# A change to a kernel

A Trainium2 kernel in Tile. Each change is traced through the code before it is run; then its result is given, and at the end why.

## The inputs

From the reference program:

~~~python
D_MODEL = 1024
BATCH = 1
SEQ = 256
DEPTH = 2
GRID_W = 64
CTX_LEN = 256
NA_HEAD_DIM = 64
NA_HEADS = D_MODEL // NA_HEAD_DIM
NA_WIDTH = NA_HEADS * NA_HEAD_DIM
NA_ROWS = 8
NA_COLS = 16
NA_QBLOCK = 128
SSM_HEAD_DIM = 64
SSM_INNER = D_MODEL
SSM_HEADS = SSM_INNER // SSM_HEAD_DIM
SSM_GROUPS = 4
SSM_STATE = 128
SSM_CONV = 5
SSM_CHUNK = 128
SSM_CONV_DIM = SSM_INNER + 2 * SSM_GROUPS * SSM_STATE
EVEN_IN = 3 * NA_WIDTH + SSM_INNER + SSM_CONV_DIM + 2 * SSM_HEADS
EVEN_MIX = NA_WIDTH + SSM_INNER
SC_WIDTH = D_MODEL
SC_CONV = 3
FFN_DIM = 256 * ((8 * D_MODEL // 3 + 255) // 256)
N_EXPERTS = 8
TOP_K = 2
EXPERT_DIM = 7 * D_MODEL // 2
MOE_BLOCK = 128
N_EVEN = (DEPTH + 1) // 2
N_ODD = DEPTH // 2
DEEPNORM_ALPHA = (2 * DEPTH) ** 0.25
DEEPNORM_BETA = (8 * DEPTH) ** -0.25
LN_EPS = 1e-5
RMS_EPS = 1e-5
kernel_name = 'hybrid_natten_ssd_shortconv_moe'
~~~

The reference program's inputs, by name, type and shape:

~~~text
x: float32 [1, 256, 1024]
c: float32 [1, 1024]
ctx: float32 [1, 256, 1024]
c_ctx: float32 [1024]
ada_w: float32 [2, 1024, 6144]
ada_b: float32 [2, 6144]
ln_g: float32 [2, 2, 1024]
ln_b: float32 [2, 2, 1024]
even_w_in: float32 [1, 1024, 6176]
na_rpb: float32 [1, 16, 15, 31]
ssm_conv_w: float32 [1, 5, 2048]
ssm_conv_b: float32 [1, 2048]
ssm_dt_bias: float32 [1, 2, 16]
ssm_a_log: float32 [1, 2, 16]
ssm_d: float32 [1, 16]
ssm_norm_w: float32 [1, 1024]
even_w_out: float32 [1, 2048, 1024]
ffn_w1: float32 [1, 1024, 2816]
ffn_w3: float32 [1, 1024, 2816]
ffn_w2: float32 [1, 2816, 1024]
sc_w_in: float32 [1, 1024, 3072]
sc_conv_w: float32 [1, 3, 1024]
sc_w_out: float32 [1, 1024, 1024]
moe_router: float32 [1, 1024, 8]
moe_w1: float32 [1, 8, 1024, 3584]
moe_w3: float32 [1, 8, 1024, 3584]
moe_w2: float32 [1, 8, 3584, 1024]
~~~

## The kernel

This version passes the check below. Parts that the changes do not touch are left out, as marked.

~~~python
from itertools import islice
import concourse.bass as bass
import concourse.tile as tile
from concourse import mybir
from concourse.masks import make_identity
F32 = mybir.dt.float32
F32R = mybir.dt.float32r
I32 = mybir.dt.int32
U32 = mybir.dt.uint32
AF = mybir.ActivationFunctionType
OP = mybir.AluOpType
AX = mybir.AxisListType
PSUM = bass.MemoryType.PSUM
DRAM = bass.MemoryType.DRAM
P = 128
D = 1024
KT = D // P
T = 256
NTT = T // P
GW = 64
ROWS = T // GW
HD = 64
HEADS = 16
NKR, NKC = 8, 16
GROUPS, HG = 4, 4
CHUNK = 128
FFN = 2816
NF = FFN // P
NE = 8
ED = 3584
NEF = ED // P
CAP = 128
ALPHA = 4 ** 0.25
EPS = 1e-5
NEG = -1e30
SPAN = 5 * 31 + GW
RAW = 2048
NRAW, MORE = 3, 6
NHI, NLO, MOREHI = 4, 4, 2
LATE = 4
EARLY = 4
RATE = 2
REST = 3
ONACT = ((0, 1), (1, 1))
LEFT = 4
X32 = 2
WIDE2 = 1
CHUNKS = ((0, 1024), (1024, 1024), (2048, 1024), (3072, 512))
class Kernel:
    def __init__(self, tc, io, out):
        self.tc, self.nc, self.io, self.out = tc, tc.nc, io, out
        self.pools = {}
    def pool(self, name, bufs=1, **kw):
        if "space" not in kw:
            kw.setdefault("side", "left")
            kw["reuse_waits"] = "tile"
        p = self.pools[name] = self.tc.tile_pool(name=name, bufs=bufs, **kw)
        return p.__enter__()
    def close(self, *names):
        for n in names:
            self.pools.pop(n).__exit__(None, None, None)
    def pad(self, pool, n):
        self.nc.vector.memset(pool.tile([P, n // 4], F32, name=f"pad{n}", bufs=1)[:, 0:1], 0.0)
    def acc(self, name="acc"):
        return self.ps.tile([P, 512], F32, name=name, tag="acc", bufs=4)
    def tmp(self, name="tmp"):
        return self.ps.tile([P, 512], F32, name=name, tag="tmp", bufs=3)
    def split(self, hi, lo, src, eng=None, heng=None):
        nc = self.nc
        if heng is None:
            self.high = nc.scalar.copy(hi, src)
        else:
            heng.tensor_copy(hi, src)
        return (eng or nc.vector).tensor_tensor(lo, src, hi.bitcast(F32), op=OP.subtract)
    def mm3(self, out, ah, al, bh, bl, start, stop):
        mm = self.nc.tensor.matmul
        mm(out, ah, bh, start=start, stop=False)
        mm(out, ah, bl, start=False, stop=False)
        mm(out, al, bh, start=False, stop=stop)
    def background(self, tasks, every):
        self.tasks, self.every, self.loads = tasks, every, 0
    def step(self):
        while self.tasks:
            if next(self.tasks[0], None) is not None:
                return
            self.tasks.pop(0)
    def drain(self):
        self.inside = True
        while self.tasks:
            self.step()
        self.inside = False
    def raw_tile(self):
        pool = next(self.special, None)
        if pool is None:
            pool = self.raws[self.nraw % len(self.raws)]
            self.nraw += 1
        return pool.tile([P, RAW], F32, name="wraw")
    def raw(self, src, kk, cols):
        r = self.raw_tile()
        if not self.inside:
            self.loads += 1
            if self.loads % self.every == 0:
                self.inside = True
                self.step()
                self.inside = False
        v = r[:, :kk * cols].rearrange("p (k c) -> p k c", k=kk)
        self.nc.sync.dma_start(v, src)
        return v
    def behind(self, later, ins):
        self.tc.add_manual_dep(later.ins, ins.ins.name, mybir.DependencyInfo(
            mybir.DependencyClass.NoSync, mybir.DependencyReason.DATA), reason="order")
    def pinned(self, ins):
        return self.tc.keep_in_program_order(ins)
    def granule(self, v):
        n, c = v.shape[1], v.shape[2]
        h = self.his[self.ngran % len(self.his)].tile([P, 1024], F32R, name="whi")
        l = self.wlo.tile([P, 1024], F32R, name="wlo")
        h, l = [t[:, :n * c].rearrange("p (k c) -> p k c", k=n) for t in (h, l)]
        self.ngran += 1
        low = self.split(h, l, v)
        if self.high_fence:
            self.behind(self.high, self.high_fence)
        if self.fences:
            self.behind(low, self.fences.pop(0))
        return h, l
    def by_feature(self, w, c0, cols, first=None):
        ahead = list(first or ())
        for c in range(c0, c0 + cols, 256):
            v = ahead.pop(0) if ahead else self.raw(w[:, :, c:c + 256], KT, 256)
            for f in range(2):
                yield self.granule(v[:, :, f * P:(f + 1) * P])
    def by_k(self, w, kk, cols, last=0):
        g = 1024 // cols
        ks = list(range(0, kk - last, RAW // cols)) + list(range(kk - last, kk + 1))
        for k0, k1 in zip(ks, ks[1:]):
            m = k1 - k0
            v = self.raw(w[:, k0:k0 + m, :], m, cols)
            for k in range(0, m, g):
                h, l = self.granule(v[:, k:k + g, :])
                for i in range(g):
                    yield k0 + k + i, h[:, i, :], l[:, i, :]
    def kpn(self, w):
        return w.rearrange("(k p) n -> p k n", p=P)
    def constants(self):
# ... lines 145 to 148 left out
        self.ident = c.tile([P, P], F32, name="ident")
        make_identity(nc, self.ident)
        self.ones = self.work.tile([P, P], F32, name="ones", bufs=1)
        nc.vector.memset(self.ones, 1.0)
        self.eps = c.tile([P, 1], F32, name="eps")
        nc.vector.memset(self.eps, EPS)
        self.ada_memory(self.work, 512)
        self.ada_bank = lambda: self.ps.tile([P, 512], F32, name="pa", tag="ada", bufs=1)
        crow = self.work.tile([16, P], F32, name="crow", bufs=1)
# ... lines 158 to 161 left out
        self.csil = c.tile([P, KT, 32], F32, name="csil")
        nc.vector.memset(self.csil, 0.0)
        nc.scalar.activation(self.csil[:, :, 0:2], pt[:, 0:16].rearrange("p (r k) -> p k r", r=2), AF.Silu)
        self.modT = [c.tile([P, 2, 48], F32, name=f"modT{i}") for i in range(2)]
    def vector_rows(self):
# ... lines 167 to 176 left out
        for s in self.vec_sets:
            rows = self.tok.tile([P, P], F32, name="vrows", bufs=2)
# ... lines 179 to 183 left out
    def vectors(self):
        nc, c = self.nc, self.const
        self.vecT = {}
        for i, (s, rows) in enumerate(zip(self.vec_sets, self.vec_rows)):
# ... lines 188 to 190 left out
            t = c.tile([P, n], F32, name=f"vecT{i}")
# ... lines 192 to 196 left out
    def ada(self, layer, m0, n, gates=(), cols=True, pin=False):
        nc, io = self.nc, self.io
        c0, c = m0 * D, n * D // 4
# ... lines 200 to 226 left out
        if gates:
            flat = self.dram.tile([4, c], F32, name=f"gates{layer}{m0}")
# ... lines 229 to 232 left out
    def steps(self, task, n):
        self.inside = True
        for _ in range(n):
            next(task)
        self.inside = False
    def ada_memory(self, pool, c):
        self.ada_bias = pool.tile([P, c], F32, name="ada_bias", bufs=1)
        self.nc.gpsimd.memset(self.ada_bias, 0.0)
        self.ada_rows = pool.tile([P, c], F32, name="ada_rows", bufs=1)
    def first_bias(self):
        self.fbias = self.tok.tile([P, 4, P], F32, name="fbias", bufs=1)
        self.nc.gpsimd.memset(self.fbias, 0.0)
        bv = self.io["ada_b"][0:1, 0:2048].rearrange("a (m q j c) -> (a m) j q c", m=2, q=4, j=2)
        for m in range(2):
            for r in range(2):
                self.nc.scalar.dma_start(self.fbias[64 * m + r:64 * m + r + 33:32], bv[m])
    def first_modulation(self, quarter):
# ... lines 250 to 262 left out
        rows = self.tok.tile([P, P], F32, name="frows", bufs=2)
# ... lines 264 to 268 left out
        mv = self.modT[0][:, :, 0:16].rearrange("p r (m k) -> p r m k", m=2)[:, :, :, h]
# ... lines 270 to 272 left out
    def even_inputs(self, quarter):
        nc = self.nc
        for k in range(2 * quarter, 2 * quarter + 2):
# ... lines 276 to 279 left out
            u = self.work.tile([P, 512], F32, name="u32", bufs=2)
# ... lines 281 to 284 left out
            self.first_high.append(self.high)
    def proj_T(self, out, w, uh, ul, n, ks=range(KT)):
        for k in ks:
            self.mm3(out[:, :n], w[0][:, k], w[1][:, k], uh[:, k, :n], ul[:, k, :n], k == 0, k == KT - 1)
        return out[:, :n]
    def proj_tok(self, w, c0, n):
        accs = [self.acc("pK") for _ in range(n // 2)]
        ks = list(self.by_k(w[:, :, c0:c0 + 256], KT, 256))
        for i in range(n):
            for k, wh, wl in ks:
                s = slice(i * P, (i + 1) * P)
                self.mm3(accs[i // 2][:, (i % 2) * 256:(i % 2 + 1) * 256], self.uh[:, k, s], self.ul[:, k, s], wh, wl,
                         k == 0, k == KT - 1)
        return [a.rearrange("p (i c) -> p i c", i=2) for a in accs]
    def conv_silu(self, p, f, ns, dst):
        nc = self.nc
        ci = self.cvp.tile([P, 2, T + 4], F32, name="ci", bufs=2)
# ... lines 302 to 304 left out
        cv = self.cvp.tile([P, 2, T], F32, name="cv", bufs=2)
# ... lines 306 to 312 left out
    def xbc_start(self, quarter):
        for wt, p in self.xbc_first:
            self.proj_T(p, wt, self.uh, self.ul, 2 * T, range(2 * quarter, 2 * quarter + 2))
    def xbc(self):
        nc = self.nc
        for blk in range(4):
            for f in range(4):
# ... lines 320 to 328 left out
                xs = self.cvp.tile([P, 2, T], F32, name="xs", bufs=2)
# ... lines 330 to 342 left out
    def dts(self):
# ... lines 344 to 346 left out
        wd = sp.tile([P, KT, 32], F32, name="wd")
        nc.gpsimd.dma_start(wd, w[:, :, 6144:6176])
        bias = sp.tile([P, 2], F32, name="dtb")
# ... lines 350 to 359 left out
        d4 = sp.tile([P, 512], F32, name="dt4")
        nc.scalar.copy(d4, p4)
        sel = sp.tile([P, 2, 2, 32], F32, name="dtsel")
# ... lines 363 to 374 left out
        self.other = sp.tile([P, P], F32, name="other")
# ... lines 376 to 380 left out
        x = sp.tile([P, CHUNK], F32, name="dx")
        nc.vector.tensor_scalar(x, p[:, :CHUNK], bias[:, 0:1], None, op0=OP.add)
        self.dtx = sp, x, bias
    def decays(self):
        nc = self.nc
        sp, x, bias = self.dtx
        row = lambda name: sp.tile([P, CHUNK], F32, name=name)
        e, z, s = row("de"), row("dz"), row("ds")
        nc.scalar.activation(e, x, AF.Abs)
        nc.scalar.activation(e, e, AF.Exp, scale=-1.0)
# ... lines 391 to 401 left out
        na = sp.tile([P, 1], F32, name="na")
# ... lines 403 to 409 left out
        self.cumd = self.dram.tile([P, CHUNK], F32, name="cumd")
        nc.gpsimd.dma_start(self.cumd, cum)
        last = sp.tile([P, 2], F32, name="last")
# ... lines 413 to 427 left out
        for j, name in enumerate(("dtc", "cumc", "remc", "farc")):
            t = self.ssd.tile([P, 2, 4, HEADS], F32, name=name)
# ... lines 430 to 437 left out
    def scan_group(self, g):
# ... lines 439 to 441 left out
        for d in range(2):
            t = sp.tile([P, 2, 4, CHUNK], F32, name=f"rb{d}", bufs=2)
# ... lines 444 to 451 left out
        cb = sp.tile([P, 2, T], F32, name="cb", bufs=1)
        nc.scalar.copy(cb, pc.rearrange("p (j i) -> p j i", j=2))
        cbm = sp.tile([P, 2, 2, P], F32, name="cbm", bufs=1)
# ... lines 455 to 458 left out
        for q in range(2):
            xw = sp.tile([P, 2, 4, HD], F32, name="xw", bufs=2)
# ... lines 461 to 467 left out
        S = sp.tile([P, 512], F32, name="S", bufs=1)
        nc.scalar.copy(S, pS)
        py = self.tmp("py")
        for h in range(4):
            col = lambda t, d, q: t[:, d, q, 4 * g + h:4 * g + h + 1]
            E = sp.tile([P, 2, 2, CHUNK], F32, name="E", bufs=2)
# ... lines 474 to 478 left out
            O = sp.tile([P, 2, P], F32, name="O", bufs=2)
            for q in range(2):
                nc.scalar.activation(O[:, q, :], rb[q][:, 1 - q, h, :], AF.Exp, bias=col(self.remc, q, q))
            M = sp.tile([P, 2, 2, P], F32, name="M", bufs=2)
            t = sp.tile([P, 2, P], F32, name="Mt", bufs=2)
# ... lines 484 to 496 left out
        for i in range(2):
# ... lines 498 to 504 left out
            for d in range(2):
                t = sp.tile([P, 4, HD], F32, name="yt", bufs=2)
# ... lines 507 to 510 left out
    def gate_norm(self):
        nc, io, sp = self.nc, self.io, self.scr
        w = self.kpn(io["even_w_in"][0])
        zs = sp.tile([P, 2, D], F32, name="zs")
# ... lines 515 to 517 left out
        ss = sp.tile([P, 2, GROUPS], F32, name="ss")
        for i in range(2):
            for g in range(GROUPS):
                yv = self.y[:, i, g * 256:(g + 1) * 256]
                nc.vector.tensor_mul(yv, yv, zs[:, i, g * 256:(g + 1) * 256])
                sq = sp.tile([P, 256], F32, name="sq", bufs=2)
                nc.scalar.activation(sq, yv, AF.Square, accum_out=ss[:, i, g:g + 1])
        nc.scalar.activation(ss, ss, AF.Sqrt, bias=self.eps, scale=1.0 / 256)
# ... lines 526 to 530 left out
    def turn_state(self, k):
        nc = self.nc
        pt = self.tmp()
        for i in range(2):
            nc.tensor.transpose(pt[:, i * P:(i + 1) * P], self.y[:, i, k * P:(k + 1) * P], self.ident)
        u = self.work.tile([P, 512], F32, name="u32", bufs=2)
        nc.vector.tensor_scalar(u[:, :T], pt[:, :T], self.vecT["norm_w"][:, k:k + 1], None, op0=OP.mult)
        self.split(self.sh[:, k, :], self.sl[:, k, :], u[:, :T])
    def values(self, blk):
        w = self.kpn(self.io["even_w_in"][0])
        c = slice(blk * 256, (blk + 1) * 256)
        for i, p in enumerate(self.proj_tok(w, 2048 + blk * 256, 4)):
            self.nc.scalar.copy(self.vtok[:, 2 * i:2 * i + 2, c], p)
    def attend_in(self, pair, wq, wk):
        nc, at = self.nc, self.att
        q = at.tile([P, T], F32, name="q", bufs=2)
        kk = at.tile([P, 2 * T], F32, name="k", bufs=2)
# ... lines 548 to 552 left out
        bias = at.tile([P, 2, 6, GW], F32, name="bias", bufs=1)
# ... lines 554 to 558 left out
    def bias_rows(self, pair):
        rpb = self.io["na_rpb"]
        rows = self.att.tile([P, 2, 224], F32, name="rows", bufs=2)
        for half in range(2):
            src = bass.AP(tensor=rpb.tensor, offset=rpb.offset + 2 * pair * 465 + (5 - half) * 31 - 48,
                          ap=[[1, GW], [465, 2], [1, SPAN]])
            self.nc.gpsimd.dma_start(rows[half * GW:(half + 1) * GW, :, :SPAN], src)
        return rows
    def attend_scores(self, q, kk, bias):
        nc, at = self.nc, self.att
        es = [None] * 4
        for i in range(2):
# ... lines 571 to 577 left out
            for h, s in enumerate(ss):
                nc.vector.tensor_tensor(s[:, :T], s[:, :T],
                                        bias[:, h, 2 - 2 * i:6 - 2 * i, :].rearrange("p r c -> p (r c)"), op=OP.add)
                m = at.tile([P, 4], F32, name="m", bufs=8)
                nc.vector.tensor_reduce(m[:, 0:1], s, axis=AX.X, op=OP.max, negate=True)
                e = at.tile([P, 512], F32, name="e", bufs=5)
# ... lines 584 to 588 left out
    def attend_out(self, pair, es):
        nc, at = self.nc, self.att
        pT = at.tile([P, 2, 4, T], F32, name="pT", bufs=1)
# ... lines 592 to 598 left out
        po = self.acc("po")
# ... lines 600 to 605 left out
    def attention(self):
        w = self.kpn(self.io["even_w_in"][0])
        wq, wk = self.by_feature(w, 0, D), self.by_feature(w, D, D)
        n = HEADS // 2
        self.rows_ahead = self.bias_rows(0)
        a = self.attend_in(0, wq, wk)
        for p in range(n):
            es = self.attend_scores(*a)
            if p + 1 < n:
                a = self.attend_in(p + 1, wq, wk)
            self.turn_state(p)
            self.attend_out(p, es)
# ... lines 618 to 622 left out
        def part(t, i, h, x):
            ah, al, k, wh, wl = x
            s = slice(i * P, (i + 1) * P)
            self.mm3(accs[i][h], ah[:, k, s], al[:, k, s], wh, wl, t == 0, t == total - 1)
# ... lines 627 to 638 left out
    def out_steps(self, todo, h):
        for ah, al, d, wk, k0, n in todo:
            for k, wh, wl in self.by_k(wk[:, :, h * 512:(h + 1) * 512], n, 512):
                yield ah, al, k + k0 + d, wh, wl
    def rstd(self, st):
        nc = self.nc
        mv = self.small.tile([P, 2], F32, name="mv", bufs=2)
        nc.vector.bn_aggr(mv, st)
        rs = self.small.tile([P, 1], F32, name="rs", bufs=2)
        nc.scalar.activation(rs, mv[:, 1:2], AF.Sqrt, bias=self.eps)
        nc.vector.reciprocal(rs, rs)
        return mv, rs
    def ready(self, func, after):
        t = self.small.tile([P, 1], F32, name="ready", bufs=1)
        self.nc.scalar.activation(t, after, func, bias=self.eps, scale=0.0)
    def residual_norm(self, accs, gate, n, factor):
        nc = self.nc
        sts = [self.small.tile([P, 2, 6], F32, name="st", bufs=2) for _ in range(NTT)]
# ... lines 657 to 663 left out
        for i in range(NTT):
            mv, rs = self.rstd(sts[i])
            nm = self.small.tile([P, 1], F32, name="nm", bufs=2)
# ... lines 667 to 673 left out
    def affine(self, pool, layer, s, nlayer, nsc, nsh):
        nc = self.nc
        li = (layer * 2 + s) * KT
        g, b = self.vecT["ln_g"][:, li:li + KT], self.vecT["ln_b"][:, li:li + KT]
        m = self.modT[nlayer][:, 0, :]
        ab = pool.tile([P, 2, KT], F32, name="ab", bufs=2)
        nc.vector.tensor_scalar_add(ab[:, 0], m[:, nsc * KT:(nsc + 1) * KT], 1.0)
        nc.vector.tensor_mul(ab[:, 1], ab[:, 0], b)
        nc.vector.tensor_add(ab[:, 1], ab[:, 1], m[:, nsh * KT:(nsh + 1) * KT])
        nc.vector.tensor_mul(ab[:, 0], ab[:, 0], g)
        return ab
    def turn(self, n, ab, hi, lo, keep=None):
        nc = self.nc
        for k in range(KT):
# ... lines 688 to 690 left out
            u = keep[:, k, :] if keep is not None else self.work.tile([P, 512], F32, name="u32", bufs=2)[:, :T]
# ... lines 692 to 695 left out
            if hi is not None:
                low = self.split(hi[:, k, :], lo[:, k, :], u)
                if k % 4 == 3:
                    self.fences.append(low)
    def norm_rows(self, layer, s, gb):
        for j, v in enumerate(("ln_g", "ln_b")):
            self.nc.sync.dma_start(gb[:, j, :], self.io[v][layer, s:s + 1, :].rearrange("a d -> (a d)")
                                   .partition_broadcast(P))
        return gb
    def keep_residual(self, n, gb, factor):
        stt = self.nc.vector.scalar_tensor_tensor
        for i in range(NTT):
            for h in range(2):
                c = slice(h * 512, (h + 1) * 512)
                r = self.h[:, i, c]
                self.pinned(stt(r, n[:, i, c], factor, gb[:, 0, c], op0=OP.mult, op1=OP.mult))
                yield
                self.pinned(stt(r, gb[:, 1, c], factor, r, op0=OP.mult, op1=OP.add))
                yield
    def ffn(self, uh, ul, hh, hl, first, later):
        nc, io = self.nc, self.io
        ws = [self.by_feature(self.kpn(io[v][0]), 0, FFN, (t,)) for v, t in zip(("ffn_w1", "ffn_w3"), first)]
        for f in range(NF):
            p = self.acc("pf")
            for j in range(2):
                self.proj_T(p[:, j * T:], next(ws[j]), uh, ul, T)
            s = self.fp.tile([P, T], F32, name="fs", bufs=2)
            nc.scalar.activation(s, p[:, :T], AF.Silu)
            nc.vector.tensor_mul(s, s, p[:, T:])
            self.split(hh[:, f, :], hl[:, f, :], s)
            next(later, None)
    def short_conv(self, uh, ul, mh, ml, first, later):
# ... lines 728 to 730 left out
        for ft in range(KT):
# ... lines 732 to 735 left out
            ci = self.fp.tile([P, T + 2], F32, name="sci", bufs=2)
            nc.gpsimd.memset(ci[:, 0:1], 0.0)
            nc.gpsimd.memset(ci[:, T + 1:T + 2], 0.0)
            gc = self.fp.tile([P, T], F32, name="sgc", bufs=2)
            nc.scalar.copy(gc, reg[0])
            nc.vector.tensor_mul(ci[:, 1:T + 1], gc, reg[1])
            cv = self.fp.tile([P, T], F32, name="scv", bufs=2)
# ... lines 743 to 749 left out
    def front(self):
        nc, io = self.nc, self.io
        two = lambda pool, name, k, n=T: (pool.tile([P, k, n], F32R, name=name + "h"),
                                          pool.tile([P, k, n], F32R, name=name + "l"))
        self.uh, self.ul = two(self.pool("u", side="right"), "u", KT, 2 * T)
        cx = self.tok = self.pool("tok")
        self.h = cx.tile([P, 2, D], F32, name="x0")
        self.hctx = cx.tile([P, 2, D], F32, name="hctx")
        xv = io["x"][0].rearrange("(i p) d -> p i d", p=P)
        self.sc1 = self.work.tile([P, 2, KT], F32, name="sc1", bufs=1)
        early = self.pool("early", EARLY)
        self.raws = [self.wraw] * NRAW + [early] * EARLY
# ... lines 762 to 785 left out
        self.raws = [self.wraw] * NRAW
        self.close("early")
        self.close("tok")
        self.vtok = self.pool("v", side="right").tile([P, 4, D], F32, name="vtok")
        self.y = self.pool("y", side="right").tile([P, 2, D], F32, name="y")
        sp = self.ssd = self.pool("ssd")
        self.xtok = sp.tile([P, 4, D], F32, name="xtok")
        self.BT = sp.tile([P, 4, T], F32, name="BT")
        self.CT = sp.tile([P, 4, T], F32, name="CT")
        self.Btok = sp.tile([P, 2, 512], F32, name="Btok")
        self.dskip = sp.tile([P, HEADS], F32, name="dskip")
        nc.gpsimd.dma_start(self.dskip, io["ssm_d"][0:1, :].rearrange("a h -> (a h)").partition_broadcast(P))
        self.tri = sp.tile([P, 2, P], F32, name="tri")
# ... lines 799 to 814 left out
        gates = gp.tile([P, 2, D], F32, name="gates")
# ... lines 816 to 824 left out
        self.raws = [self.wraw] * NRAW + [more]
        self.ah, self.al = two(self.pool("mixa"), "mixa", KT)
        at = self.att = self.pool("att")
        self.window = at.tile([P, GW], F32, name="window")
# ... lines 829 to 837 left out
        self.raws = [self.wraw] * NRAW
        self.close("att", "more0", "y", "v", "u")
        more = self.pool("more1", 4)
        self.raws = [self.wraw] * NRAW + [more] * 4
        self.special = iter([self.wraw] * 10)
        fp = self.fp = self.pool("f", side="right")
        self.h = fp.tile([P, 2, D], F32, name="h")
        nc.sync.dma_start(self.h, xv)
        n = fp.tile([P, 2, D], F32, name="n")
# ... lines 847 to 857 left out
        gb = self.norm_rows(0, 0, fp.tile([P, 2, D], F32, name="rows", bufs=1))
        hh, hl = two(f2, "fh", NF)
        gate1 = fp.tile([P, D], F32, name="gate2")
# ... lines 861 to 863 left out
        self.raws, self.nraw = [more] * 3 + [self.wraw] * NRAW, 0
# ... lines 865 to 874 left out
        gb = self.norm_rows(0, 1, fp.tile([P, 2, D], F32, name="rows", bufs=1))
# ... lines 876 to 880 left out
        self.last = self.pool("last")
        self.n = self.in_last()
        self.wide = self.pool("wide", MORE)
        self.raws, self.nraw = [self.wide] * MORE + [self.wraw] * NRAW, 0
# ... lines 885 to 894 left out
    def route_constants(self):
        nc, lp = self.nc, self.late
        self.pad(lp, 96)
        self.slots = lp.tile([P, P], F32, name="slots")
        nc.gpsimd.iota(self.slots, pattern=[[1, P]], base=0, channel_multiplier=0, allow_small_or_imprecise_dtypes=True)
        t = self.fp.tile([P, P], F32, name="before32")
# ... lines 901 to 903 left out
        self.before = lp.tile([P, P], F32R, name="before")
        nc.gpsimd.tensor_copy(self.before, t)
        self.onesr = lp.tile([P, P], F32R, name="onesr")
        nc.gpsimd.tensor_copy(self.onesr, self.ones)
        self.router = self.work.tile([P, 512], F32, name="u32", bufs=2)[:, :KT * 32].rearrange("p (k e) -> p k e", k=KT)
        nc.gpsimd.memset(self.router, 0.0)
        nc.gpsimd.dma_start(self.router[:, :, :NE], self.kpn(self.io["moe_router"][0]))
        self.groups = lp.tile([P, NE], F32, name="groups")
# ... lines 912 to 915 left out
    def in_last(self):
        return self.last.tile([P, RAW], F32, name="wraw").rearrange("p (i d) -> p i d", i=2)
    def route(self):
# ... lines 919 to 931 left out
        l4 = mo.tile([P, 512], F32, name="x32", bufs=X32)[:, :T]
# ... lines 933 to 939 left out
        lg = mo.tile([P, NTT, NE], F32, name="lg")
        self.pad(mo, 64)
        nc.vector.tensor_copy(lg, pl[:, :NTT * NE].rearrange("p (i e) -> p i e", i=NTT))
        top = mo.tile([P, NTT, 8], F32, name="top")
        idx = mo.tile([P, NTT, 8], U32, name="idx")
# ... lines 945 to 947 left out
        idf = mo.tile([P, NTT, 2], F32, name="idf")
        nc.vector.tensor_copy(idf, idx[:, :, 0:2])
        oh = mo.tile([P, NTT * 2, NE], F32, name="oh")
# ... lines 951 to 953 left out
        A = mo.tile([P, NTT, NE], F32R, name="A")
# ... lines 955 to 959 left out
        last = nc.tensor.matmul(pp[:, 8:16], self.before, A[:, 1, :], start=False, stop=True)
        with self.tc.issue_after(last.ins):
            self.steps(self.gate_task, 1)
        self.pos = mo.tile([P, NTT, NE], F32, name="pos")
        nc.vector.tensor_copy(self.pos, pp[:, 0:16].rearrange("p (i e) -> p i e", i=NTT))
        self.A = A.bitcast(F32)
        gw = mo.tile([P, NTT, 2], F32, name="gw")
# ... lines 967 to 971 left out
        go = mo.tile([P, NTT * 2, NE], F32, name="go")
        nc.vector.tensor_tensor(go, oh, gw.rearrange("p i r -> p (i r)").unsqueeze(2).to_broadcast([P, NTT * 2, NE]),
                                op=OP.mult)
        self.G = mo.tile([P, NTT, NE], F32, name="G")
# ... lines 976 to 978 left out
    def overfull(self):
# ... lines 980 to 983 left out
        cnt = mo.tile([P, NE], F32, name="cnt")
        self.pad(mo, 320)
        nc.vector.tensor_copy(cnt, pp[:, 0:8])
        big = mo.tile([P, 8], F32, name="big")
        bix = mo.tile([P, 8], U32, name="bix")
        nc.vector.max(out=big, in_=cnt)
        nc.vector.max_index(out=bix, in_max=big, in_values=cnt)
        ov = mo.tile([P, 8], F32, name="ov")
        nov = mo.tile([P, 1], F32, name="nov")
        nc.vector.tensor_scalar(ov, big, float(CAP), None, op0=OP.is_gt)
        nc.vector.tensor_reduce(nov, ov, axis=AX.X, op=OP.add)
        self.bixi = mo.tile([P, 8], I32, name="bixi")
        nc.vector.tensor_copy(self.bixi, bix)
        self.bixf = mo.tile([P, 8], F32, name="bixf")
        nc.vector.tensor_copy(self.bixf, bix)
        self.novi = mo.tile([P, 1], I32, name="novi")
        nc.vector.tensor_copy(self.novi, nov)
    def bank(self, name="bank"):
        return self.ps.tile([P, 512], F32, name=name, tag="bank", bufs=8)
    def places(self, pos, A):
        pe = self.mo.tile([P, NTT, 2, CAP], F32R, name="pe", bufs=1)
        for j, (p, a) in enumerate(zip(pos, A)):
            for i in range(NTT):
                one = self.nc.vector.tensor_scalar(pe[:, i, j, :], self.slots, p[i], a[i],
                                                   op0=OP.is_equal, op1=OP.mult)
        return pe, one
    def gathered(self, pe, k0, n, ne=2):
        banks = []
        for k in range(k0, k0 + n):
            if k % 2 == 0:
                banks.append(self.bank())
            c = slice(k * P, (k + 1) * P)
            out = banks[-1][:, k % 2 * 256:k % 2 * 256 + ne * CAP]
            for i in range(NTT):
                for j, part in enumerate((self.nh, self.nl)):
                    self.nc.tensor.matmul(out, part[:, i, c], pe[:, i, :ne].rearrange("p e c -> p (e c)"),
                                          start=(i == 0 and j == 0), stop=(i == NTT - 1 and j == 1))
        return banks
    def modulated(self, banks, k0, j, n, x32, quick=False):
        for k in range(n):
            v = banks[k // 2][:, k % 2 * 256 + j * CAP:k % 2 * 256 + (j + 1) * CAP]
            sc, sh = [self.ab[:, t, k0 + k:k0 + k + 1] for t in range(2)]
            if quick and k % 2:
                self.nc.vector.tensor_scalar(x32[:, k, :], v, sc, sh, op0=OP.mult, op1=OP.add)
            else:
                self.nc.scalar.activation(x32[:, k, :], v, AF.Identity, scale=sc, bias=sh)
    def gather(self, e, xs, quick=False):
        col = lambda t: [[t[:, i, e + j:e + j + 1] for i in range(NTT)] for j in range(2)]
        pe, one = self.places(col(self.pos), col(self.A))
        self.pair = pe, col(self.G)
        x32 = lambda n: (self.mo.tile([P, 512], F32, name="x32", bufs=X32)[:, :n * P]
                         .rearrange("p (k c) -> p k c", k=n))
        if quick:
            self.fences = [one]
            held = []
            for k0 in range(0, KT, 2):
                b = self.gathered(pe, k0, 2)
                held.append(b)
                x = x32(2)
                self.modulated(b, k0, 0, 2, x, True)
                self.fences.append(self.split(*[t[:, k0:k0 + 2, :] for t in xs[0]], x))
            yield
            for k0 in range(0, KT, 4):
# ... lines 1047 to 1049 left out
            yield
        else:
            for k0 in range(0, KT, 4):
                b = self.gathered(pe, k0, 4)
# ... lines 1054 to 1058 left out
    def rest(self, pe, G, j):
# ... lines 1060 to 1066 left out
        back = mo.tile([P, T], F32R, name="back", bufs=2)
        nc.vector.tensor_copy(back, pt[:, :T])
        gs = mo.tile([P, 1], F32, name="gs", bufs=2)
        nc.vector.tensor_copy(gs, pt[:, T:T + 1])
        return back, gs
    def weigh(self, po, gs):
        nc, mo = self.nc, self.hid
        parts = []
        for h in range(2):
            c = slice(h * 512, (h + 1) * 512)
            o = self.mo.tile([P, 512], F32, name="x32", bufs=X32)
            nc.vector.scalar_tensor_tensor(o, po[h], gs, self.gate_last[:, c], op0=OP.mult, op1=OP.mult)
            oh = mo.tile([P, 512], F32R, name="hth", bufs=2)
            ol = mo.tile([P, 512], F32R, name="htl", bufs=2)
            self.split(oh, ol, o)
            parts.append((oh, ol))
        return parts
    def combine(self, parts, back):
        nc = self.nc
        for h, (oh, ol) in enumerate(parts):
            c = slice(h * 512, (h + 1) * 512)
            for i in range(NTT):
                pc = self.bank()
                nc.tensor.matmul(pc, back[:, i * P:(i + 1) * P], oh, start=True, stop=False)
                nc.tensor.matmul(pc, back[:, i * P:(i + 1) * P], ol, start=False, stop=True)
                nc.vector.tensor_add(self.h[:, i, c], self.h[:, i, c], pc)
    def rows3(self, banks, ah, al, wh, wl, start, stop):
        mm = self.nc.tensor.matmul
        at = lambda w, b: w[:, b * 512:(b + 1) * 512]
        for b, p in enumerate(banks):
            mm(p, ah, at(wh, b), start=start, stop=False)
            mm(p, al, at(wh, b), start=False, stop=False)
        for b, p in enumerate(banks):
            mm(p, ah, at(wl, b), start=False, stop=stop)
    def up(self, w, c0, n, x, amid=None):
        banks = [self.bank() for _ in range(n // 512)]
        kk = RAW // n
        for k0 in range(0, KT, kk):
            if amid and k0 == KT // 2:
                amid()
            v = self.raw(w[:, k0:k0 + kk, c0:c0 + n], kk, n)
            for k1 in range(0, kk, 1024 // n):
                wh, wl = self.granule(v[:, k1:k1 + 1024 // n])
                for j in range(1024 // n):
                    k = k0 + k1 + j
                    self.rows3(banks, x[0][:, k], x[1][:, k], wh[:, j], wl[:, j], k == 0, k == KT - 1)
        return banks
    def down(self, w, c0, ht, po):
        n = 4 * len(ht)
        for j, wh, wl in self.by_k(w[:, c0 // P:c0 // P + n], n, D):
            th, tl = ht[j // 4]
            k = c0 // P + j
            self.rows3(po, th[:, j % 4], tl[:, j % 4], wh, wl, k == 0, k == NEF - 1)
    def turn_hidden(self, hs, n, two=True):
        nc = self.nc
        out = []
        for j0 in range(0, n // P, 4):
            pt = self.bank()
            for j in range(4):
                nc.tensor.transpose(pt[:, j * P:(j + 1) * P], hs[:, (j0 + j) * P:(j0 + j + 1) * P], self.ident)
            v = pt.rearrange("p (j c) -> p j c", j=4)
            if two:
                t = [self.hid.tile([P, 512], F32R, name=v, bufs=2).rearrange("p (j c) -> p j c", j=4)
                     for v in ("hth", "htl")]
                self.split(t[0], t[1], v)
            else:
                t = self.mo.tile([P, 512], F32, name="x32", bufs=X32).rearrange("p (j c) -> p j c", j=4)
                nc.scalar.copy(t, v)
            out.append(t)
        return out
    def gate_up(self, hs, banks):
        for b, p in enumerate(banks):
            self.nc.scalar.activation(hs[:, b * 512:(b + 1) * 512], p, AF.Silu)
    def hidden(self, hs, banks):
        for b, p in enumerate(banks):
            s = hs[:, b * 512:(b + 1) * 512]
            self.nc.vector.tensor_mul(s, s, p)
    def experts(self):
        nc, io, mo = self.nc, self.io, self.mo
        w1, w3, w2 = [io[v][0] for v in ("moe_w1", "moe_w3", "moe_w2")]
        def fetch(e):
            xs = []
            for _ in range(2):
                x2 = mo.tile([P, 2, KT * CAP], F32R, name="x2", tag="x2", bufs=3)
                xs.append([x2[:, j].rearrange("p (k c) -> p k c", k=KT) for j in range(2)])
            return xs, self.gather(e, xs, e == 0)
        xs, steps = fetch(0)
        next(steps)
        after = None
        for e in range(NE):
            wu = [self.kpn(w[e]) for w in (w1, w3)]
            wd = self.kpn(w2[e])
            po, last, x = None, None, xs[e % 2]
            for c, (c0, n) in enumerate(CHUNKS):
                def turned():
                    nonlocal last
                    last = c0 - n, self.turn_hidden(hs, n)
                first = self.up(wu[0], c0, n, x, turned if c == 1 else None)
                if e == 0 and c == 0:
                    next(steps)
                    back, gs = self.rest(*self.pair, 0)
                    self.overfull()
                    for _ in self.keep_residual(self.n, self.rows, ALPHA):
                        pass
                hs = self.hid.tile([P, 1024], F32, name="hs", bufs=1)
                self.gate_up(hs, first)
                if c == 0 and after:
                    after, parts = None, after()
                second = self.up(wu[1], c0, n, x)
                self.hidden(hs, second)
                if c > 0:
                    po = po or [self.bank(), self.bank()]
                    self.down(wd, *last, po)
                elif e > 0:
                    self.combine(*parts)
                if c > 0:
                    last = c0, self.turn_hidden(hs, n)
                if e % 2 and e + 1 < NE and c in (1, 2):
                    if c == 1:
                        xn, steps = fetch(e + 1)
                    next(steps)
                if c == 2 and e + 1 < NE:
                    nxt = self.rest(*self.pair, (e + 1) % 2)
            def after(wd=wd, last=last, po=po, gs=gs, back=back):
                self.down(wd, *last, po)
                return self.weigh(po, gs), back
            if e + 1 < NE:
                back, gs = nxt
                if e % 2:
                    xs = xn
        parts = after()
        self.combine(*parts)
        self.last_rows = self.in_last()
        nc.vector.tensor_copy(self.last_rows[:, :, 0:1], po[1][:, 0:2].unsqueeze(2))
        self.norm_rows(1, 1, self.last_rows)
        self.raws = self.ring
        self.spill()
    def spill(self):
        nc, io, mo, tc = self.nc, self.io, self.mo, self.tc
        w1, w3, w2 = [io[v][0] for v in ("moe_w1", "moe_w3", "moe_w2")]
        n = nc.values_load(self.novi[0:1, 0:1], min_val=0, max_val=3,
                           skip_runtime_bounds_check_because="512 choices hold at most three counts above 128")
        turn = mo.tile([P, 1], F32, name="turn")
        nc.vector.memset(turn, 0.0)
        with tc.For_i(0, n) as r:
            e = nc.values_load(self.bixi[0:1, bass.ds(r, 1)], min_val=0, max_val=NE - 1,
                               engines=(mybir.EngineType.SP,),
                               skip_runtime_bounds_check_because="an index among eight")
            m = mo.tile([P, 2, NE], F32, name="sm")
            nc.vector.tensor_scalar(m[:, 0], self.slots[:, 0:NE], turn, None, op0=OP.is_equal)
            nc.vector.tensor_mul(m[:, 0], m[:, 0], self.bixf)
            ef = mo.tile([P, 8], F32, name="sef")
            nc.vector.tensor_reduce(ef[:, 0:1], m[:, 0], axis=AX.X, op=OP.add)
            nc.vector.tensor_scalar(m[:, 1], self.slots[:, 0:NE], ef[:, 0:1], None, op0=OP.is_equal)
            nc.vector.tensor_scalar_add(turn, turn, 1.0)
            for i in range(NTT):
                for j, v in enumerate((self.pos, self.A, self.G)):
                    nc.vector.tensor_mul(m[:, 0], m[:, 1], v[:, i, :])
                    nc.vector.tensor_reduce(ef[:, 2 + 2 * j + i:3 + 2 * j + i], m[:, 0], axis=AX.X, op=OP.add)
            nc.vector.tensor_scalar_add(ef[:, 2:4], ef[:, 2:4], -float(CAP))
            at = lambda j: [ef[:, 2 + 2 * j + i:3 + 2 * j + i] for i in range(NTT)]
            x = mo.tile([P, 2, KT * CAP], F32R, name="x2", tag="x2", bufs=3).bitcast(F32)
            x = [x[:, 0, j * 512:(j + 1) * 512].rearrange("p (k c) -> p k c", k=4) for j in range(2)]
            pe, _ = self.places([at(0)], [at(1)])
            for k0 in range(0, KT, 4):
                self.modulated(self.gathered(pe, k0, 4, 1), k0, 0, 4, x[k0 // 4])
            back, gs = self.rest(pe, [at(2)], 0)
            po = [self.bank(), self.bank()]
            for c0 in range(0, ED, 512):
                hs = self.hid.tile([P, 1024], F32, name="hs", bufs=1)
                for use, w in ((self.gate_up, w1), (self.hidden, w3)):
                    wv = self.kpn(w[bass.ds(e, 1)].rearrange("a k n -> (a k) n"))
                    b = self.bank()
                    for k0 in range(0, KT, 4):
                        v = self.raw(wv[:, k0:k0 + 4, c0:c0 + 512], 4, 512)
                        for k in range(4):
                            nc.tensor.matmul(b, x[k0 // 4][:, k], v[:, k], start=(k0 + k == 0), stop=(k0 + k == KT - 1))
                    use(hs, [b])
                wv = self.kpn(w2[bass.ds(e, 1)].rearrange("a k n -> (a k) n"))
                th, = self.turn_hidden(hs, 512, False)
                for k0 in range(0, 4, 2):
                    k1 = c0 // P + k0
                    v = self.raw(wv[:, k1:k1 + 2, :], 2, D)
                    for k in range(2):
                        for h in range(2):
                            nc.tensor.matmul(po[h], th[:, k0 + k], v[:, k, h * 512:(h + 1) * 512],
                                             start=(k1 + k == 0), stop=(k1 + k == NEF - 1))
            self.combine(self.weigh(po, gs), back)
    def back_end(self):
        nc, io = self.nc, self.io
        mo = self.mo = self.pool("moe")
        self.h = mo.tile([P, 2, D], F32, name="hl")
        self.nh = mo.tile([P, 2, D], F32R, name="nh")
        self.nl = mo.tile([P, 2, D], F32R, name="nl")
# ... lines 1261 to 1263 left out
        self.ps = self.pool("ps2", 8, space=PSUM, reuse_waits="tile")
        self.tmp = self.acc = self.bank
        self.rows = self.norm_rows(1, 0, mo.tile([P, 2, D], F32, name="rows", tag="x2", bufs=3))
        wide2 = self.pool("wide2", WIDE2)
        self.hid = self.pool("hid")
        self.his = self.his + [self.pool("whi2", MOREHI)] * MOREHI
        ring = [self.raws[(self.nraw + j) % len(self.raws)] for j in range(len(self.raws))]
        self.ring = ring[:-1] + [wide2] * WIDE2 + ring[-1:]
        self.raws, self.nraw = self.ring[:-1] + [self.last] + self.ring[-1:], 0
        self.experts()
        self.last_norm(self.last_rows)
    def last_norm(self, gb):
        nc = self.nc
        ov = self.out[0].rearrange("(i p) d -> p i d", p=P)
        sm = lambda name, n: self.small.tile([P, NTT, n], F32, name=name, bufs=1)
        mv, rs, nm = sm("mv2", 2), sm("rs2", 1), sm("nm2", 1)
        for i in range(NTT):
            st = self.small.tile([P, 2, 6], F32, name="st", bufs=2)
            for h in range(2):
                nc.vector.bn_stats(st[:, h, :], self.h[:, i, h * 512:(h + 1) * 512])
            nc.vector.bn_aggr(mv[:, i], st)
        nc.scalar.activation(rs, mv[:, :, 1:2], AF.Sqrt, bias=self.eps)
        nc.vector.reciprocal(rs, rs)
        nc.vector.scalar_tensor_tensor(nm, mv[:, :, 0:1], -1.0, rs, op0=OP.mult, op1=OP.mult)
        for i, h in ((0, 0), (0, 1), (1, 0), (1, 1)):
            s = slice(h * 512, (h + 1) * 512)
            r = self.h[:, i, s]
            if i == h:
                eng = nc.vector if i else nc.gpsimd
                nc.scalar.activation(r, r, AF.Identity, scale=rs[:, i], bias=nm[:, i])
                eng.tensor_tensor(r, r, gb[:, 0, s], op=OP.mult)
                eng.tensor_tensor(r, r, gb[:, 1, s], op=OP.add)
            else:
                nc.vector.scalar_tensor_tensor(r, r, mv[:, i, 0:1], gb[:, 0, s], op0=OP.subtract, op1=OP.mult)
                nc.vector.scalar_tensor_tensor(r, r, rs[:, i], gb[:, 1, s], op0=OP.mult, op1=OP.add)
            nc.sync.dma_start(ov[:, i, s], r)
    def run(self):
        self.const = self.pool("const")
        self.small = self.pool("small", 2)
        self.work = self.pool("work", 2, side="right")
        self.dram = self.pool("dram", 1, space=DRAM)
        self.ps = self.pool("ps", 4, space=PSUM)
        self.wraw = self.pool("wraw", NRAW)
        self.raws, self.nraw, self.special = [self.wraw], 0, iter(())
        self.ngran, self.fences, self.high_fence, self.first_high = 0, [], None, []
        self.tasks, self.every, self.loads, self.inside = [], 1, 0, False
        self.his = [self.pool("whi", NHI)] * NHI
        self.wlo = self.pool("wlo", NLO)
        self.gate_last = self.const.tile([P, D], F32, name="gate_last")
        self.constants()
        self.front()
        self.back_end()
        self.close(*list(self.pools)[::-1])
def tile_backbone(tc, io, out):
    Kernel(tc, io, out).run()
_INS = ['x', 'c', 'ctx', 'c_ctx', 'ada_w', 'ada_b', 'ln_g', 'ln_b', 'even_w_in', 'na_rpb', 'ssm_conv_w', 'ssm_conv_b',
        'ssm_dt_bias', 'ssm_a_log', 'ssm_d', 'ssm_norm_w', 'even_w_out', 'ffn_w1', 'ffn_w3', 'ffn_w2', 'sc_w_in',
        'sc_conv_w', 'sc_w_out', 'moe_router', 'moe_w1', 'moe_w3', 'moe_w2']
_OUTS = [((1, 256, 1024), 'float32')]
def kernel(**inputs):
# ... lines 1324 to 1327 left out
    from concourse.bass_utils import run_bass_kernel_spmd as _run
    nc = _bacc.Bacc("TRN2", target_bir_lowering=False, num_devices=1)
    arrays, args, outs = {}, {}, []
    for name in _INS:
        a = _np.ascontiguousarray(inputs[name])
        arrays[f"in_{name}_dram"] = a
        args[name] = nc.dram_tensor(f"in_{name}_dram", a.shape, _mybir.dt.from_np(a.dtype), kind="ExternalInput").ap()
    for i, (shape, dtype) in enumerate(_OUTS):
        dt = _mybir.dt.from_np(_np.dtype(dtype))
        outs.append(nc.dram_tensor(f"out_{i}_dram", shape, dt, kind="ExternalOutput").ap())
    with _tile.TileContext(nc, schedule_with_timeline_sim=True) as tc:
        tile_backbone(tc, args, outs[0])
    r = _run(nc, [arrays], core_ids=[0])
# ... lines 1341 to 1343 left out
~~~

## The check

Each version is built for the chip and then run in the instruction-level simulator with its race detector on. The run must end, and the outputs must be finite and agree with the reference within bounds. A version can fail by a data race, a semaphore race, a deadlock, NaN or inf, wrong values, a read of memory that it has not written, or a refusal by the build. The simulator fills memory that was never written with NaN and refuses most reads of bytes that still belong to an earlier tile. Tile gives a tile its slot at its first write; tiles of one tag take their slots in the order in which the code first writes them, while other ready work may be reordered; a deadlock over slots is found when the kernel is built.

## Change 1, to the kernel above

~~~diff
--- before.py
+++ after.py
@@ -72,8 +72,10 @@
         else:
             heng.tensor_copy(hi, src)
         return (eng or nc.vector).tensor_tensor(lo, src, hi.bitcast(F32), op=OP.subtract)
-    def mm3(self, out, ah, al, bh, bl, start, stop):
+    def mm3(self, out, ah, al, bh, bl, start, stop, pin=False):
         mm = self.nc.tensor.matmul
+        if pin:
+            mm = lambda *a, **k: self.pinned(self.nc.tensor.matmul(*a, **k))
         mm(out, ah, bh, start=start, stop=False)
         mm(out, ah, bl, start=False, stop=False)
         mm(out, al, bh, start=False, stop=stop)
@@ -1079,11 +1081,11 @@
             oh = mo.tile([P, 512], F32R, name="hth", bufs=2)
             ol = mo.tile([P, 512], F32R, name="htl", bufs=2)
             self.split(oh, ol, o)
-            parts.append((oh, ol))
+            parts.append((h, oh, ol))
         return parts
     def combine(self, parts, back):
         nc = self.nc
-        for h, (oh, ol) in enumerate(parts):
+        for h, oh, ol in parts:
             c = slice(h * 512, (h + 1) * 512)
             for i in range(NTT):
                 pc = self.bank()
@@ -1117,6 +1119,13 @@
             th, tl = ht[j // 4]
             k = c0 // P + j
             self.rows3(po, th[:, j % 4], tl[:, j % 4], wh, wl, k == 0, k == NEF - 1)
+    def down_last(self, w, c0, ht, po):
+        ks = [x for x in self.by_k(w[:, c0 // P:c0 // P + 4], 4, D)]
+        th, tl = ht
+        for h in range(2):
+            for j, wh, wl in ks:
+                s = slice(h * 512, (h + 1) * 512)
+                self.mm3(po[h], th[:, j], tl[:, j], wh[:, s], wl[:, s], False, j == 3, pin=True)
     def turn_hidden(self, hs, n, two=True):
         nc = self.nc
         out = []
@@ -1194,13 +1203,16 @@
                 back, gs = nxt
                 if e % 2:
                     xs = xn
-        parts = after()
-        self.combine(*parts)
+        c0, (ht,) = last
+        self.down_last(wd, c0, ht, po)
+        self.raws = self.ring
+        self.spill()
+        parts = self.weigh(po, gs)
+        self.combine(parts, back)
+        self.ready(AF.Sqrt, parts[1][1][:, 0:1].bitcast(F32))
         self.last_rows = self.in_last()
         nc.vector.tensor_copy(self.last_rows[:, :, 0:1], po[1][:, 0:2].unsqueeze(2))
         self.norm_rows(1, 1, self.last_rows)
-        self.raws = self.ring
-        self.spill()
     def spill(self):
         nc, io, mo, tc = self.nc, self.io, self.mo, self.tc
         w1, w3, w2 = [io[v][0] for v in ("moe_w1", "moe_w3", "moe_w2")]
@@ -1285,18 +1297,17 @@
         nc.scalar.activation(rs, mv[:, :, 1:2], AF.Sqrt, bias=self.eps)
         nc.vector.reciprocal(rs, rs)
         nc.vector.scalar_tensor_tensor(nm, mv[:, :, 0:1], -1.0, rs, op0=OP.mult, op1=OP.mult)
-        for i, h in ((0, 0), (0, 1), (1, 0), (1, 1)):
+        for i, h in ((0, 0), (1, 0), (0, 1), (1, 1)):
             s = slice(h * 512, (h + 1) * 512)
-            r = self.h[:, i, s]
-            if i == h:
-                eng = nc.vector if i else nc.gpsimd
-                nc.scalar.activation(r, r, AF.Identity, scale=rs[:, i], bias=nm[:, i])
-                eng.tensor_tensor(r, r, gb[:, 0, s], op=OP.mult)
-                eng.tensor_tensor(r, r, gb[:, 1, s], op=OP.add)
+            r = v = self.h[:, i, s]
+            if h == 0:
+                nc.vector.scalar_tensor_tensor(v, r, mv[:, i, 0:1], gb[:, 0, s], op0=OP.subtract, op1=OP.mult)
+                nc.vector.scalar_tensor_tensor(v, v, rs[:, i], gb[:, 1, s], op0=OP.mult, op1=OP.add)
             else:
-                nc.vector.scalar_tensor_tensor(r, r, mv[:, i, 0:1], gb[:, 0, s], op0=OP.subtract, op1=OP.mult)
-                nc.vector.scalar_tensor_tensor(r, r, rs[:, i], gb[:, 1, s], op0=OP.mult, op1=OP.add)
-            nc.sync.dma_start(ov[:, i, s], r)
+                nc.scalar.activation(v, r, AF.Identity, scale=rs[:, i], bias=nm[:, i])
+                nc.vector.tensor_tensor(v, v, gb[:, 0, s], op=OP.mult)
+                nc.vector.tensor_tensor(v, v, gb[:, 1, s], op=OP.add)
+            nc.sync.dma_start(ov[:, i, s], v)
     def run(self):
         self.const = self.pool("const")
         self.small = self.pool("small", 2)
~~~

### Trace

1. The hunks in order.
 - `mm3` gains `pin=False`; when set, each matmul goes through `self.pinned`.
 - `weigh` appends `(h, oh, ol)`, and `combine` iterates over those triples.
 - New `down_last` covers the last chunk of the last expert: `po[0]`, `po[1]`, four weight granules, tags `whi` and `wlo`.
 - The tail of `experts`: `down_last`, then `self.raws = self.ring`, `spill`, `weigh`, `combine`, `ready`, `last_rows`. Formerly `spill` came last. Tags touched include `bank`, `back`, `gs`, `hth`, `htl`, `x32`, `ready`, `wraw`.
 - `last_norm`: new order and a new split between ScalarE and VectorE; GpSimd drops out.

2. Are all consumers of `parts` converted? `after` returns `self.weigh(po, gs), back`, and `self.combine(*parts)` passes that as `(parts, back)`. `spill` calls `self.combine(self.weigh(po, gs), back)`. The tail calls `self.combine(parts, back)`. Each reaches `for h, oh, ol in parts`, and the h values 0, 1 equal the old enumerate indices. Closed.

3. Shapes in `down_last`. At e = 7, c = 3, `last = c0, self.turn_hidden(hs, n)` with c0 = 3072, n = 512. `turn_hidden` runs j0 over range(0, 4, 4), one trip, so `out` has one element `[hi, lo]`. `c0, (ht,) = last` unpacks it, and `th, tl = ht` gives two [P, 4, 128] views. The weight slice is `w[:, 24:28]` of 28 k-tiles. `by_k` with kk = 4, cols = 1024 has g = 1 and ks = [0, 2] + [4]; two raws of m = 2 yield j = 0, 1, 2, 3 with wh, wl of [P, 1024]. `wh[:, s]` is 512 wide, one bank. The operands are F32R on both sides.

4. Is the accumulation the same sum? For expert 7, `down` ran at c = 1, 2, 3 with c0 = 0, 1024, 2048, covering k = 0..23; k = 0 carried start. `down_last` adds k = 24..27 with start False: th·wh, th·wl, tl·wh. `rows3` had the same three products. The stop falls on j == 3's third matmul for each h, after the twelve matmuls of that bank. PSUM as the Trainium skill states it adds where the bits are set, and a start matmul in the same bank clears them; `po[0]` and `po[1]` are separate bank tiles. Nothing restarts them.

5. Can holding all four granules deadlock? `ks = [x for x in self.by_k(...)]` writes four lows before the first matmul. `wlo` has `NLO` = 4, so the four previous lows must be released; their readers are earlier `up` and `down` matmuls, which need nothing from these granules. The highs rotate over six entries, four of `whi` with 4 buffers and two of `whi2` with 2; any four consecutive entries take at most four and two. The two raws come from distinct ring steps and are released by the splits. Four live of four fits, with no fifth requested before the matmuls.

6. Does `pinned` accept a matmul? It hands the returned instruction to `keep_in_program_order`, as `keep_residual` does with VectorE instructions, and a matmul returns an object of the same kind (`last = nc.tensor.matmul(...)`, `last.ins`). The lambda forwards the keywords. The pinned order is h = 0, j = 0..3, then h = 1, consistent with the data dependencies, so no cycle is formed with the older pinned VectorE work from expert 0.

7. The main question: `po`, `back` and `gs` of expert 7 now live across `tc.For_i`. The tag `bank` has 8 slots. Is reuse strictly rotating, so that the loop would need `po`'s slot? `po` of every expert but the last already survives far more than eight allocations: chunk 1's turn, two `up` calls per chunk, and the next expert's first `up` before `after()`. Slots therefore come from a free pool. With 2 held, 6 remain. In the loop, `gathered(pe, k0, 4, 1)` takes two banks, twice, each pair freed by `modulated`; `rest` uses a bank `pt` (partly left out); then `b`, `b`, the transpose, then the inner `po` at its first write. From there, 2 inner are held and 4 are free for one or two at a time. `combine` takes `pc` singly. No shortage.

8. `back` and `gs` have bufs = 2. Expert 7's pair was made at e = 6, c = 2. Expert 6's `gs` is last read by `after()` in e = 7, c = 0, and its `back` by `combine` there, so one slot of each is free when the loop starts. The loop body writes one `back` and one `gs`, read by its own `weigh` and `combine` and released within the trip. One held plus one in the loop equals two. This is exactly full, but each trip asks for only one.

9. Other tags in the loop: `hs` bufs = 1, with expert 7's last `hs` read by `turn_hidden` before. `hth` and `htl` bufs = 2: `ht` is read by `down_last`, ahead of the loop, then the loop's `weigh` takes two and the final `weigh` two more after it. `x32` bufs = 2 is consumed by splits or matmuls. `pe` bufs = 1 was last read at e = 6's `rest`. `x2` bufs = 3: expert 7's x is read by its `up` matmuls before. All of these release ahead of the loop.

10. Is the order over the loop safe? The post-loop reads of `po` by VectorE depend on the pre-loop matmuls through Tile's tracking, and the back edge is a full barrier besides. `self.h` receives the spill's addition first and the ordinary one second; addition differs only in rounding. With n = 0 the loop adds nothing and `po` is untouched. `turn`, `bixf` and `slots` are read as before.

11. `self.ready(AF.Sqrt, parts[1][1][:, 0:1].bitcast(F32))`: `parts[1]` is `(1, oh, ol)`, so `[1]` is `oh`, written by `split`'s ScalarE copy just before. No later `hth` is written, so the bytes still belong to it. The activation computes sqrt(0·x + eps) with finite x. The tile `ready` is [P, 1] F32 and its growth is at most tiny. Legal.

12. `last_rows` now comes after the loop. `in_last` takes the one slot of `self.last`; the earlier raw there may be one of `down_last`'s, read by its splits. `self.ring` excludes `self.last`, and `spill` uses the ring, so the loop does not touch it. The copy from `po[1]` finds the bank still held, and both `norm_rows` DMAs then overwrite both halves, ordered by write after write.

13. `last_norm`: pairs (0,0), (1,0), (0,1), (1,1) cover the output once each. For h = 0: (r − mean)·g, then ·rs + b. For h = 1: rs·r + nm with nm = −mean·rs, then ·g, + b. Both are the layer norm. `mv[:, i, 0:1]`, `rs[:, i]` and `nm[:, i]` are [P, 1]. The statistics loop reads every half before any in-place write, and `v` is `r`, so each DMA reads the final bytes.

14. Weighing. `rest` is partly left out; only its printed tiles were counted. No fault was found. The riskiest access is the read of expert 7's `po` after the loop, closed by `bufs=8` with a free pool, and of `back`, closed by `bufs=2` with expert 6's tile already released. A slot rule specific to loops is the remaining risk. The forecast is that this version passes.

Verdict before the run: it passes the check (chance of passing: 85 in 100).

### Result

The version deadlocked.

~~~text
DeadlockException: Deadlock detected!
Tile bank_16417 (needed by I-16378, BassTileLoopBlock from kernel.py::1223) is waiting for a slot of tag 'bank' (without tag= or offset=, a tile's tag is its name) of pool 'ps2' (bufs=8); only 2 of that tag's slots are held (by bank_15736, bank_15737), but this control-flow block can't start until as many are free as its body uses.
If the tiles on a line above must be live at the same time, raise bufs= for their tag or give some of them another tag.
  line 1349, in kernel: with _tile.TileContext(nc, schedule_with_timeline_sim=True) as tc:
~~~

## Trying a fix

The message says the loop block, not a single tile in it, waits for `bank`: 2 of 8 slots are held, so its body must use more than the 6 left. Step 7 counted simultaneous live tiles, but the block can't start until as many slots are free as its body uses. The held pair is expert 7's `po`, read after the loop by `weigh` and the `last_rows` copy. Moving `self.spill()` ahead of those reads set the fault off. This repair keeps both sums outside the loop's tag within 8 PSUM banks: `po` gets its own tag of 2 and `bank` keeps 6. Weighing alone before the loop, with `combine` left after it, would instead hold both `hth` and both `htl` slots, which the body needs. `back` and `gs` hold one of 2 each; the body writes one each.

~~~diff
--- before.py
+++ after.py
@@ -1002,5 +1002,7 @@
         nc.vector.tensor_copy(self.novi, nov)
     def bank(self, name="bank"):
-        return self.ps.tile([P, 512], F32, name=name, tag="bank", bufs=8)
+        return self.ps.tile([P, 512], F32, name=name, tag="bank", bufs=6)
+    def out_bank(self):
+        return self.ps.tile([P, 512], F32, name="po", tag="po", bufs=2)
     def places(self, pos, A):
         pe = self.mo.tile([P, NTT, 2, CAP], F32R, name="pe", bufs=1)
@@ -1185,5 +1187,5 @@
                 self.hidden(hs, second)
                 if c > 0:
-                    po = po or [self.bank(), self.bank()]
+                    po = po or [self.out_bank(), self.out_bank()]
                     self.down(wd, *last, po)
                 elif e > 0:
~~~

No `bank` tile stays live over the loop, so all 6 slots are free at its start, and 6 + 2 fills PSUM's eight banks. Each expert requests `po` at chunk 1, after the previous pair was weighed at chunk 0. The tightest printed count is expert 0: four gathered banks in `held` plus two of the first `up`, exactly 6. Left-out lines that take another bank there, or another tag that overlaps the loop, are the main risks; passing is likely. Chance of passing: 84 in 100.

The patched version passed the check.

The run confirms that the block starts once expert 7's sums are off the `bank` tag; the patched version was not run on a chip. The patch cures the fault for the check and keeps the whole change. It gives up two rotating `bank` slots. The message implies that the body used more than 6 of the 8 slots in the failed build, and the patched build shows that 6 are enough when the tag has 6; neither gives the smallest number that it needs. Another place to mend is the order in `experts`: `weigh`, `combine` and the copy before `self.spill()`, as before the change.

## Why change 1 failed

The deciding rule comes from the message: for a tag whose tiles in the body are all first written there, as those of `bank` are here, a control-flow block starts only when as many slots are free as its body uses. Here the tiles of `po`, whose readers in `weigh` stand after the block, were not released to let it start. Before the change, `parts = after()`, `self.combine(*parts)` and the copy from `po[1]` all preceded `self.spill()`, so no bank was held across the block.

On a chip. The build stops while the instructions are being ordered, so no program exists and nothing reaches a chip.

The trace in hindsight. Step 7 asked the right question and closed it wrongly: "With 2 held, 6 remain ... No shortage." It counted banks live at once, as for straight-line code, and assumed that a loop draws slots one at a time while it runs. A tally of the `bank` tiles created in the printed part of `spill` gives 31: 4 in two `gathered` calls, 2 for `po`, 7 × 3 = 21 over the `c0` trips and 4 in `combine`. A body with that many can spread over all the slots of its tag, however few are live at once. The patched version passes with a tag of six that is free at the loop's entry.

Steps 8 and 9 reason by lifetimes too. For `back` and `gs` the body creates one tile each beside one held, which also fits the block's rule. Step 10 checked data order across the loop, not whether the loop could start. Step 14 named "A slot rule specific to loops" as the remaining risk but did not test it. Its clause "closed by `bufs=8` with a free pool" repeated the error of step 7, so its "No fault was found" and its forecast of a pass were wrong.

To carry over. When a change moves a `tc.For_i` block ahead of the last reader of a tile, count, for each tag that the tile shares with the loop body, the slots still held at the block's entry against all the slots the body uses, not against the number live at once inside it.
